# A change to a kernel

A Trainium2 kernel in Tile. Each change is traced through the code before it is run; then its result is given, and at the end why.

## The inputs

From the reference program:

~~~python
D_MODEL = 1024
BATCH = 1
SEQ = 512
DEPTH = 1
CHUNK = 64
Q_BLOCK = 128
N_MEM = 256
HEAD_DIM = 64
A_HEADS = 4
A_QK_DIM = HEAD_DIM
A_V_DIM = 2 * HEAD_DIM
B_HEADS = 8
B_DIM = HEAD_DIM
B_LEFT_CHUNKS = 8
B_BAND = B_LEFT_CHUNKS + 1
REL_CLIP = 128
C_HEADS = 4
C_DIM = 128
D_FF = 2816
ROPE_THETA = 10000.0
EPS = 1e-6
NEG = -1e30
N_BRANCH = 3
A_Q = A_HEADS * 2 * A_QK_DIM
A_V = A_HEADS * A_V_DIM
B_W = B_HEADS * B_DIM
C_W = C_HEADS * C_DIM
BRANCH_W = 512
IN_COLS = 2 * A_Q + A_V + 3 * B_W + C_W
kernel_name = "hybrid_streaming_diff_chunk_mem_layer"
_first_inputs = setup_inputs
_narrow_inputs = setup_inputs
~~~

The reference program's inputs, by name, type and shape:

~~~text
x: float32 [1, 512, 1024]
mem: float32 [1, 256, 1024]
ffn1_norm: float32 [1, 1024]
ffn1_wg: float32 [1, 1024, 2816]
ffn1_wu: float32 [1, 1024, 2816]
ffn1_wd: float32 [1, 2816, 1024]
mix_norm: float32 [1, 1024]
w_in: float32 [1, 1024, 3584]
a_q_norm: float32 [1, 64]
a_k_norm: float32 [1, 64]
a_lambda: float32 [1, 4, 64]
a_sub_norm: float32 [1, 128]
b_q_norm: float32 [1, 64]
b_k_norm: float32 [1, 64]
b_rel_bias: float32 [1, 8, 257]
mem_norm: float32 [1, 1024]
w_mem_kv: float32 [1, 1024, 1024]
c_q_norm: float32 [1, 128]
c_k_norm: float32 [1, 128]
w_gate: float32 [1, 1024, 3072]
b_gate: float32 [1, 3072]
w_branch: float32 [1, 3, 512, 1024]
w_out: float32 [1, 1024, 1024]
ffn2_norm: float32 [1, 1024]
ffn2_wg: float32 [1, 1024, 2816]
ffn2_wu: float32 [1, 1024, 2816]
ffn2_wd: float32 [1, 2816, 1024]
final_norm: float32 [1, 1024]
~~~

## The kernel

This version passes the check below.

~~~python
import math
from contextlib import ExitStack
import numpy as np
import concourse.bass as bass
import concourse.tile as tile
from concourse import mybir
from concourse.masks import make_identity
from concourse._compat import with_exitstack
F32 = mybir.dt.float32
F32R = mybir.dt.float32r
AF = mybir.ActivationFunctionType
ALU = mybir.AluOpType
AX = mybir.AxisListType
PSUM = bass.MemoryType.PSUM
P = 128
D = 1024
S = 512
NT = S // P
ND = D // P
DFF = 2816
NF = DFF // P
NM = 256
NMT = NM // P
EPS = 1e-6
NEG = -1e30
AHEAD = 600
LAMBDA_INIT = 0.8 - 0.6 * math.exp(-0.3 * 0)
C_SCALE = 128 ** -0.5
@with_exitstack
def layer_kernel(ctx: ExitStack, tc: tile.TileContext, a: dict, out: bass.AP):
    nc = tc.nc
    base = ctx.enter_context(tc.tile_pool(name="base", bufs=1))
    pp = ctx.enter_context(tc.tile_pool(name="pp", bufs=1, space=PSUM, reuse_waits="tile"))
    BANKS = {"s": 2, "g": 2, "p": 1, "o": 1, "t": 2}
    def f32(ap):
        return ap.bitcast(F32)
    def bank(tag):
        return pp.tile([P, 512], F32, tag=tag, name="ps_" + tag, bufs=BANKS[tag])
    turn = [0]
    def pair():
        tags = (("s", "s"), ("g", "g"), ("p", "o"))[turn[0] % 3]
        turn[0] += 1
        return [bank(t) for t in tags]
    def buf4k(name):
        return base.tile([P, 1024], F32, tag="raw", name=name, bufs=5)
    def split(raw, hi, lo):
        nc.scalar.copy(out=hi, in_=raw)
        nc.vector.tensor_tensor(out=lo, in0=raw, in1=f32(hi), op=ALU.subtract)
    norm_pool = [None]
    def scratch(name):
        pool, tag, bufs = norm_pool[0]
        return pool.tile([P, 1024], F32, tag=tag, name=name, bufs=bufs)
    def load(src, n):
        raw = buf4k("wraw")[:, :n]
        dst = raw
        if len(src.shape) == 3:
            dst = raw.rearrange("p (a b) -> p a b", a=src.shape[1])
        nc.sync.dma_start(out=dst, in_=src)
        return raw
    def weight(src, n, pool=None, tags=("whi", "wlo"), bufs=4):
        raw = load(src, n)
        hi, lo = ((pool or base).tile([P, 1024], F32R, tag=t, name=t, bufs=bufs)[:, :n] for t in tags)
        split(raw, hi, lo)
        return hi, lo
    def mm3(ps, st, mv, first, last):
        nc.tensor.matmul(ps, lhsT=st[0], rhs=mv[0], start=first, stop=False)
        nc.tensor.matmul(ps, lhsT=st[0], rhs=mv[1], start=False, stop=False)
        return nc.tensor.matmul(ps, lhsT=st[1], rhs=mv[0], start=False, stop=last)
    def tiny(name, n=8, bufs=4):
        return base.tile([P, 8], F32, tag="y_" + name, name=name, bufs=bufs)[:, :n]
    def rsqrt(ms, who=""):
        n = ms.shape[-1]
        rs = tiny("rs" + who, n)
        nc.gpsimd.tensor_tensor(out=rs, in0=ms, in1=mhalf[:, :n], op=ALU.pow)
        return rs
    def rsqrt_mean(ss, n, inv, who):
        ms = tiny("ms" + who, n)
        nc.vector.tensor_scalar(out=ms, in0=ss, scalar1=inv, scalar2=EPS, op0=ALU.mult, op1=ALU.add)
        return rsqrt(ms, who)
    def load_gain(name):
        g = scratch("gain")
        nc.sync.dma_start(out=g, in_=a[name].partition_broadcast(P))
        return g
    def square_half(src, dump, ss):
        nc.scalar.activation(out=dump, in_=src, func=AF.Square, scale=1.0 / 32.0, accum_out=ss)
    def norm_half(xn, src, rs, gain, dh):
        d = slice(dh * 512, dh * 512 + 512)
        nc.vector.scalar_tensor_tensor(out=xn[:, d], in0=src[:, d], scalar=rs, in1=gain[:, d],
                                       op0=ALU.mult, op1=ALU.mult)
    def transpose_half(xn, hh, hl, t, dh):
        ps = bank("t")
        for k in range(4):
            c = (dh * 4 + k) * P
            nc.tensor.transpose(ps[:, k * P:(k + 1) * P], xn[:, c:c + P], ident)
        cols = slice(t * P, (t + 1) * P)
        split(ps.rearrange("p (k t) -> p k t", k=4), hh[:, dh * 4:dh * 4 + 4, cols], hl[:, dh * 4:dh * 4 + 4, cols])
    def norm_T(src, ss, gain, h, t):
        ms = tiny("ms", 1)
        nc.vector.tensor_scalar(out=ms, in0=ss[:, 0:1], scalar1=EPS, scalar2=ss[:, 1:2], op0=ALU.add, op1=ALU.add)
        rs = rsqrt(ms)
        xn = scratch("xn")
        for dh in range(2):
            norm_half(xn, src, rs, gain, dh)
            transpose_half(xn, h[0], h[1], t, dh)
    def rows_T(src, gain, h, t):
        ss = tiny("ss", 2)
        dump = scratch("sq")
        for dh in range(2):
            d = slice(dh * 512, dh * 512 + 512)
            square_half(src[:, d], dump[:, d], ss[:, dh:dh + 1])
        norm_T(src, ss, gain, h, t)
    def new_hT():
        hh = base.tile([P, ND, S], F32R, tag="hh", name="hh")
        hl = base.tile([P, ND, S], F32R, tag="hl", name="hl")
        return hh, hl
    memp = tc.tile_pool(name="memp", bufs=1, reuse_waits="tile")
    mem_pool = memp.__enter__()
    norm_pool[0] = (mem_pool, "norm", 3)
    x_dram = nc.dram_tensor("x_mid", (S, D), F32, kind="Internal").ap()
    x_sb = base.tile([P, NT, D], F32, tag="xy", name="x_sb")
    x_v = a["x"].rearrange("(t p) d -> p t d", p=P)
    for t in range(NT):
        nc.sync.dma_start(out=x_sb[:, t, :], in_=x_v[:, t, :])
        if t == 0:
            gain1 = load_gain("ffn1_norm")
    ident = base.tile([P, P], F32, name="ident")
    make_identity(nc, ident)
    identr = base.tile([P, P], F32R, name="identr")
    nc.vector.tensor_copy(out=identr, in_=ident)
    mhalf = base.tile([P, 8], F32, name="mhalf")
    nc.vector.memset(mhalf, -0.5)
    def add_product(x_sb, stat, nk, w, scale, after=None, rest_tags=None):
        chunks = [(k, min(2, nk - k)) for k in range(0, nk, 2)]
        ntail = 3
        sss = {}
        for dh in range(2):
            d = slice(dh * 512, dh * 512 + 512)
            acc = pair() + pair()
            def chunk(c, *where):
                k0, n = c
                src = w[k0 * P:(k0 + n) * P, d].rearrange("(k p) d -> p k d", p=P)
                return weight(src, n * 512, *where)
            def mms(t, c, wc):
                k0, n = c
                for k in range(n):
                    mm3(acc[t], stat(k0 + k, t), (wc[0][:, k * 512:k * 512 + 512], wc[1][:, k * 512:k * 512 + 512]),
                        k0 + k == 0, k0 + k == nk - 1)
            for c in chunks[:-ntail]:
                wc = chunk(c)
                for t in range(NT):
                    mms(t, c, wc)
            where = [(base, rest_tags, 2)] * 2 + [()] if rest_tags else [()] * ntail
            rest = [(c, chunk(c, *wh)) for c, wh in zip(chunks[-ntail:], where)]
            for t in range(NT):
                for c, wc in rest:
                    mms(t, c, wc)
                nc.vector.scalar_tensor_tensor(out=x_sb[:, t, d], in0=acc[t], scalar=scale, in1=x_sb[:, t, d],
                                               op0=ALU.mult, op1=ALU.add)
                if after:
                    if dh == 0:
                        sss[t] = tiny("sst", 2)
                    square_half(x_sb[:, t, d], acc[t], sss[t][:, dh:dh + 1])
                    if dh == 1:
                        after(t, sss[t])
    def ffn(pre, x_sb, h, after, between=None):
        w1 = a[pre + "_w1"]
        wd = a[pre + "_wd"]
        hh, hl = h
        nf = NF // 2
        with tc.tile_pool(name=pre, bufs=1, reuse_waits="tile") as fp:
            for half in range(2):
                f0 = half * nf
                gt = []
                def up_mm(ps, w, c0, c1):
                    for k in range(ND):
                        o = slice(k * P, (k + 1) * P)
                        mm3(ps[:, c0:c1], (w[0][:, o], w[1][:, o]), (hh[:, k, c0:c1], hl[:, k, c0:c1]),
                            k == 0, k == ND - 1)
                def finish(ps_g, ps_u):
                    sg = fp.tile([P, S], F32, tag="sg", name="sg", bufs=2)
                    nc.scalar.activation(out=sg, in_=ps_g, func=AF.Silu)
                    pr = fp.tile([P, S], F32, tag="pr", name="pr", bufs=2)
                    nc.vector.tensor_tensor(out=pr, in0=sg, in1=ps_u, op=ALU.mult)
                    gh = fp.tile([P, S], F32R, tag="gh", name="gh", bufs=nf)
                    gl = fp.tile([P, S], F32R, tag="gl", name="gl", bufs=nf)
                    split(pr, gh, gl)
                    gt.append((gh, gl))
                ft = 0
                while ft < nf:
                    group = 2 if half == 0 and ft == 0 else 1
                    ws, pss = [], []
                    for i in range(group):
                        ws.append([weight(w1[f0 + ft + i, j], 1024) for j in range(2)])
                        pss.append(pair())
                    for c0, c1 in [(0, 256), (256, 512)] if group == 2 else [(0, 512)]:
                        for i in range(group):
                            for j in range(2):
                                up_mm(pss[i][j], ws[i][j], c0, c1)
                    for i in range(group):
                        finish(*pss[i])
                    ft += group
                def stat(k, t):
                    return tuple(g[:, t * P:(t + 1) * P] for g in gt[k])
                add_product(x_sb, stat, nf, wd[f0 * P:(f0 + nf) * P, :], 0.5, after if half else None)
                if half == 0 and between:
                    between()
    mT = [mem_pool.tile([P, ND, NM], F32R, name=n) for n in ("mh", "ml")]
    def mem_rows():
        gain = load_gain("mem_norm")
        for t in range(NMT):
            mt = scratch("mt")
            nc.sync.dma_start(out=mt, in_=a["mem"][t * P:(t + 1) * P, :])
            rows_T(mt, gain, mT, t)
    h1 = new_hT()
    for t in range(NT):
        rows_T(x_sb[:, t, :], gain1, h1, t)
    mix_in = {}
    def row_mix(t, ss):
        if t == 0:
            mix_in["g"] = load_gain("mix_norm")
            mix_in["h"] = new_hT()
        norm_T(x_sb[:, t, :], ss, mix_in["g"], mix_in["h"], t)
        nc.sync.dma_start(out=x_dram[t * P:(t + 1) * P, :], in_=x_sb[:, t, :])
    ffn("ffn1", x_sb, h1, row_mix, between=mem_rows)
    h2 = mix_in["h"]
    def heads(ap, n):
        return ap.rearrange("p (h d) -> p h d", h=n)
    def rows_product(acc, actT, w, c0, **where):
        for c in range(4):
            wc = weight(w[c * 256:(c + 1) * 256, c0:c0 + 512].rearrange("(k p) n -> p k n", p=P), 1024, **where)
            for t, ps in enumerate(acc):
                for j in range(2):
                    k, o = 2 * c + j, slice(j * 512, j * 512 + 512)
                    mm3(ps, tuple(m[:, k, t * P:(t + 1) * P] for m in actT), (wc[0][:, o], wc[1][:, o]),
                        k == 0, k == ND - 1)
        return acc
    def head_norm(src, dst, sq):
        nh, hd = src.shape[1], src.shape[2]
        nc.scalar.activation(out=sq, in_=src, func=AF.Square)
        ss = tiny("hss", nh)
        nc.vector.tensor_reduce(out=ss, in_=sq, axis=AX.X, op=ALU.add)
        rs = rsqrt_mean(ss, nh, 1.0 / hd, "h")
        nc.vector.tensor_tensor(out=dst, in0=src, in1=rs.unsqueeze(2).broadcast_to([P, nh, hd]), op=ALU.mult)
    def norm4(ps, yn, sq, gain):
        head_norm(heads(ps, 4), heads(yn, 4), heads(sq, 4))
        v = heads(yn, 4)
        nc.vector.tensor_tensor(out=v, in0=v, in1=gain.unsqueeze(1).broadcast_to([P, 4, 128]), op=ALU.mult)
        return yn
    def split_heads(ps, dst, cols):
        for h in range(4):
            split(ps[:, h * P:(h + 1) * P], dst[h][0][:, cols], dst[h][1][:, cols])
    def heads_T(yn, dst, cols):
        ps = bank("t")
        for h in range(4):
            nc.tensor.transpose(ps[:, h * P:(h + 1) * P], yn[:, h * P:(h + 1) * P], ident)
        split_heads(ps, dst, cols)
    mem_w = dict(pool=mem_pool, tags=("mwh", "mwl"), bufs=2)
    gck = mem_pool.tile([P, P], F32, name="gck")
    nc.sync.dma_start(out=gck, in_=a["c_k_norm"].partition_broadcast(P))
    mkT = [base.tile([P, 4, NM], F32R, tag="w4", name=n, bufs=2) for n in ("mkh", "mkl")]
    mk_ps = rows_product([bank("s") for _ in range(NMT)], mT, a["w_mem_kv"], 0, **mem_w)
    for t in range(NMT):
        yn = mem_pool.tile([P, 512], F32, tag="mk", name="mk", bufs=3)
        sq = mem_pool.tile([P, 512], F32, tag="mk", name="mksq", bufs=3)
        heads_T(norm4(mk_ps[t], yn, sq, gck), [(mkT[0][:, h, :], mkT[1][:, h, :]) for h in range(4)],
                slice(t * P, (t + 1) * P))
    cq_ps = rows_product([bank(t) for t in ("g", "g", "p", "o")], h2, a["w_in"], 3072)
    mv_ps = rows_product([bank("s") for _ in range(NMT)], mT, a["w_mem_kv"], 512, **mem_w)
    mv = base.tile([P, NMT, 512], F32, tag="kx", name="mv", bufs=2)
    for t in range(NMT):
        nc.scalar.copy(out=mv[:, t, :], in_=mv_ps[t])
    memp.__exit__(None, None, None)
    norm_pool[0] = (base, "raw", 5)
    y_sb = base.tile([P, ND, S], F32, tag="xy", name="y_sb")
    mix = tc.tile_pool(name="mix", bufs=1, reuse_waits="tile")
    mp = mix.__enter__()
    def bcast(name, src, n):
        g = mp.tile([P, n], F32, name=name)
        nc.sync.dma_start(out=g, in_=src.partition_broadcast(P))
        return g
    gcq = bcast("gcq", a["c_q_norm"], 128)
    gsub = bcast("gsub", a["a_sub_norm"], 128)
    nc.vector.tensor_scalar(out=gsub, in0=gsub, scalar1=1.0 - LAMBDA_INIT, scalar2=None, op0=ALU.mult)
    gb = mp.tile([P, 2, 64], F32, name="gb")
    ga = mp.tile([P, 2, 64], F32, name="ga")
    for g, pre in ((ga, "a"), (gb, "b")):
        nc.sync.dma_start(out=g[:, 0, :], in_=a[pre + "_q_norm"].partition_broadcast(P))
        nc.sync.dma_start(out=g[:, 1, :], in_=a[pre + "_k_norm"].partition_broadcast(P))
        nc.vector.tensor_scalar(out=g[:, 0, :], in0=g[:, 0, :], scalar1=0.125, scalar2=None, op0=ALU.mult)
    cg = mp.tile([P, NT, 2, 64], F32, name="cg")
    sg = mp.tile([P, NT, 2, 64], F32, name="sg")
    rope = a["rope"].rearrange("(t p) c j -> p t c j", p=P)
    for c in range(2):
        nc.sync.dma_start(out=cg[:, :, c, :], in_=rope[:, :, 0, :])
        nc.sync.dma_start(out=sg[:, :, c, :], in_=rope[:, :, 1, :])
        nc.gpsimd.tensor_tensor(out=cg[:, :, c, :], in0=cg[:, :, c, :],
                                in1=ga[:, c, :].unsqueeze(1).broadcast_to([P, NT, 64]), op=ALU.mult)
        for hf in range(2):
            o, i = slice(hf * 32, hf * 32 + 32), slice(32 - hf * 32, 64 - hf * 32)
            nc.gpsimd.tensor_tensor(out=sg[:, :, c, o], in0=sg[:, :, c, o],
                                    in1=ga[:, c, i].unsqueeze(1).broadcast_to([P, NT, 32]), op=ALU.mult)
    la = mp.tile([P, 2, 2, 64], F32, tag="y2", name="la", bufs=2)
    nc.sync.dma_start(out=la, in_=a["a_lambda"].rearrange("(u v) d -> u v d", u=2).partition_broadcast(P))
    lp = mp.tile([P, 2, 64], F32, tag="yb", name="lp", bufs=1)
    nc.vector.tensor_tensor(out=lp, in0=la[:, :, 0, :], in1=la[:, :, 1, :], op=ALU.mult)
    le = mp.tile([P, 4], F32, name="le")
    nc.vector.tensor_reduce(out=le[:, 0:2], in_=lp, axis=AX.X, op=ALU.add)
    nc.scalar.activation(out=le[:, 0:2], in_=le[:, 0:2], func=AF.Exp)
    nlam = le[:, 2:3]
    nc.vector.tensor_scalar(out=nlam, in0=le[:, 1:2], scalar1=-LAMBDA_INIT, scalar2=le[:, 0:1],
                            op0=ALU.add, op1=ALU.subtract)
    hb = mp.tile([P, 24], F32, name="hb")
    with nc.allow_non_contiguous_dma(reason="3072 words, once"):
        nc.sync.dma_start(out=hb, in_=a["b_gate"].rearrange("(n p) -> p n", p=P))
    nc.vector.tensor_scalar(out=hb, in0=hb, scalar1=0.5, scalar2=None, op0=ALU.mult)
    def p_tile(name):
        return mp.tile([P, 512], F32, tag="p", name=name, bufs=4)
    def pT_tile(name):
        return mp.tile([P, 512], F32, tag="pT", name=name, bufs=2)
    def proj_rows(ps, chunks, t, n):
        cols = slice(t * P, (t + 1) * P)
        for k in range(ND):
            w = chunks[k // 2]
            o = slice((k % 2) * n, (k % 2) * n + n)
            mm3(ps[:, :n], (h2[0][:, k, cols], h2[1][:, k, cols]), (w[0][:, o], w[1][:, o]), k == 0, k == ND - 1)
            yield
    def new_oT(name):
        return (mp.tile([P, S], F32R, tag="oh", name=name + "h", bufs=9),
                mp.tile([P, S], F32R, tag="ol", name=name + "l", bufs=9))
    def p_transposed(pt, n):
        ps = bank("t")
        for j in range(n):
            nc.tensor.transpose(ps[:, j * P:(j + 1) * P], pt[:, j * P:(j + 1) * P], ident)
        pT = pT_tile("pT")
        nc.scalar.copy(out=pT[:, :n * P], in_=ps[:, :n * P])
        return pT
    class MemStep:
        cq = [new_oT("cq") for _ in range(4)]
        def __init__(self, i):
            self.i = i
            self.qs = slice(i * P, (i + 1) * P)
        def proj(self):
            yn = mp.tile([P, 512], F32, tag="fh" if self.i < 2 else "fl", name="yn", bufs=2)
            sq = mp.tile([P, 512], F32, tag="gt", name="sq", bufs=2)
            self.yn = norm4(cq_ps[self.i], yn, sq, gcq)
        def qt(self):
            heads_T(self.yn, self.cq, self.qs)
        def sc(self):
            qs = self.qs
            self.sum = tiny("sum", 4)
            self.pts = []
            for hp in range(2):
                s_ps = bank("s")
                sv = heads(s_ps, 2)
                for j in range(2):
                    h = 2 * hp + j
                    mm3(sv[:, j, :], tuple(v[:, qs] for v in self.cq[h]), (mkT[0][:, h, :], mkT[1][:, h, :]), True, True)
                nm = tiny("nm", 2)
                nc.vector.tensor_reduce(out=nm, in_=sv, axis=AX.X, op=ALU.max, negate=True)
                nc.vector.tensor_scalar(out=nm, in0=nm, scalar1=C_SCALE, scalar2=None, op0=ALU.mult)
                pt = p_tile("p")
                for j in range(2):
                    h = 2 * hp + j
                    nc.scalar.activation(out=heads(pt, 2)[:, j, :], in_=sv[:, j, :], func=AF.Exp, scale=C_SCALE,
                                         bias=nm[:, j:j + 1], accum_out=self.sum[:, h:h + 1])
                self.pts.append(pt)
        def pt(self):
            self.pT = [p_transposed(pt, 4) for pt in self.pts]
        def pv(self):
            self.o = bank("g")
            for hp, pT in enumerate(self.pT):
                for j in range(4):
                    h, m = 2 * hp + j // NMT, j % NMT
                    hs = slice(h * P, (h + 1) * P)
                    nc.tensor.matmul(self.o[:, hs], lhsT=pT[:, j * P:(j + 1) * P], rhs=mv[:, m, hs],
                                     start=m == 0, stop=m == NMT - 1)
            nc.vector.reciprocal(out=self.sum, in_=self.sum)
            self.ot_sb = mp.tile([P, 512], F32, tag="fl", name="ot", bufs=2)
            nc.vector.tensor_tensor(out=heads(self.ot_sb, 4), in0=heads(self.o, 4),
                                    in1=self.sum.unsqueeze(2).broadcast_to([P, 4, P]), op=ALU.mult)
        def ot(self):
            ps = bank("t")
            for h in range(4):
                nc.tensor.transpose(ps[:, h * P:(h + 1) * P], self.ot_sb[:, h * P:(h + 1) * P], ident)
            split_heads(ps, oc, self.qs)
    class Unit:
        def __init__(self, u, oT):
            self.u, self.isa, self.oT = u, u < 4, oT
            self.ws = None
        def start(self):
            self.ws = [weight(a["w_u"][self.u, c], 768) for c in range(4)]
            self.qk = mp.tile([P, 4, S], F32R, tag="qk", name="qk", bufs=2)
            self.kx = base.tile([P, 2, S], F32R, tag="kx", name="kx", bufs=2)
            self.v = mp.tile([P, NT, P], F32, tag="vt", name="vt", bufs=2)
            if not self.isa:
                self.wb = base.tile([P, 2, 512], F32, tag="w4", name="wb", bufs=2)
                for c in range(2):
                    nc.sync.dma_start(out=self.wb[:, c, :], in_=a["relb"][(self.u - 4) * 2 + c])
                nc.gpsimd.memset(self.wb[0:64, :, 448:512], NEG)
    class UnitStep:
        def __init__(self, unit, i):
            self.un, self.i = unit, i
            self.qs = slice(i * P, (i + 1) * P)
        def proj(self):
            un, t = self.un, self.i
            if t == 0:
                un.start()
            ps = bank("p")
            yield from proj_rows(ps, un.ws, t, 384)
            with tc.high_priority(offset=AHEAD):
                x = heads(ps[:, 0:256], 4)
                sq = mp.tile([P, 4, 64], F32, tag="squ", name="squ", bufs=1)
                nc.scalar.activation(out=sq, in_=x, func=AF.Square)
                nc.scalar.copy(out=un.v[:, t, :], in_=ps[:, 256:384])
                ss = tiny("hss", 4)
                nc.vector.tensor_reduce(out=ss, in_=sq, axis=AX.X, op=ALU.add)
                rs = rsqrt_mean(ss, 4, 1.0 / 64, "h")
                y2 = mp.tile([P, 4, 64], F32, tag="y2", name="y2", bufs=2)
                xq, y2q = (v.rearrange("p (g c) d -> p g c d", g=2) for v in (x, y2))
                def rep(tab):
                    return tab.unsqueeze(2).broadcast_to([P, 2, 2, tab.shape[-1]])
                if un.isa:
                    yb = mp.tile([P, 4, 64], F32, tag="yb", name="yb", bufs=1)
                    ybq = yb.rearrange("p (g c) d -> p g c d", g=2)
                    for hf in range(2):
                        o, i = slice(hf * 32, hf * 32 + 32), slice(32 - hf * 32, 64 - hf * 32)
                        nc.vector.tensor_tensor(out=ybq[:, :, :, o], in0=xq[:, :, :, i], in1=rep(sg[:, t, :, o]),
                                                op=ALU.mult)
                    nc.vector.tensor_tensor(out=y2q, in0=xq, in1=rep(cg[:, t, :, :]), op=ALU.mult)
                    nc.vector.tensor_tensor(out=y2, in0=y2, in1=yb, op=ALU.add)
                else:
                    nc.vector.tensor_tensor(out=y2q, in0=xq, in1=rep(gb), op=ALU.mult)
                nc.vector.tensor_tensor(out=y2, in0=y2, in1=rs.unsqueeze(2).broadcast_to([P, 4, 64]), op=ALU.mult)
                hl = mp.tile([P, 4, 3, 64], F32R, tag="hl3", name="hl3", bufs=2)
                nc.scalar.copy(out=hl[:, :, 0, :], in_=y2)
                nc.vector.tensor_tensor(out=hl[:, :, 1, :], in0=y2, in1=f32(hl[:, :, 0, :]), op=ALU.subtract)
                nc.scalar.copy(out=hl[:, 2:4, 2, :], in_=y2[:, 2:4, :])
            self.hl = hl
        def qt(self):
            un, hl, qs = self.un, self.hl, self.qs
            p1 = bank("t")
            for c in range(4):
                nc.tensor.transpose(p1[:, c * P:(c + 1) * P].bitcast(F32R),
                                    hl[:, c, 0:2, :].rearrange("p a b -> p (a b)"), identr)
            nc.scalar.copy(out=un.qk[:, :, qs], in_=heads(p1, 4))
            p2 = bank("t")
            for c in range(2):
                nc.tensor.transpose(p2[:, c * P:(c + 1) * P].bitcast(F32R),
                                    hl[:, 2 + c, 1:3, :].rearrange("p a b -> p (a b)"), identr)
            nc.vector.tensor_copy(out=un.kx[:, :, qs], in_=heads(p2[:, 0:256], 2))
        def sc(self):
            un, i, qs = self.un, self.i, self.qs
            nk = (i + 1) * P
            self.pts = []
            self.sum = tiny("sum", 2)
            for c in range(2):
                s_ps = bank("s")
                q = un.qk[:, c, qs]
                for j, k in enumerate((un.qk[:, 2 + c, :nk], un.kx[:, c, :nk])):
                    out_ = s_ps[:, :nk]
                    if i == 0:
                        k, out_ = k.unsqueeze(1).broadcast_to([P, 2, P]), heads(s_ps[:, :256], 2)
                    nc.tensor.matmul(out_, lhsT=q, rhs=k, start=j == 0, stop=j == 1)
                pt = p_tile("p")[:, :nk]
                self.pts.append(pt)
                nm = tiny("nm", 1)
                src = s_ps[:, :nk]
                if un.isa:
                    nc.vector.memset(s_ps[0:64, nk - 64:nk], NEG)
                else:
                    nc.vector.tensor_tensor(out=pt, in0=src, in1=un.wb[:, c, 512 - nk:512], op=ALU.add)
                    src = pt
                nc.vector.tensor_reduce(out=nm, in_=src, axis=AX.X, op=ALU.max, negate=True)
                nc.scalar.activation(out=pt, in_=src, func=AF.Exp, bias=nm, accum_out=self.sum[:, c:c + 1])
            self.rr = tiny("rr", 2)
            nc.vector.reciprocal(out=self.rr, in_=self.sum)
            if un.isa:
                cf = tiny("cf", 1)
                nc.vector.tensor_scalar(out=cf, in0=self.rr[:, 1:2], scalar1=self.sum[:, 0:1], scalar2=nlam,
                                        op0=ALU.mult, op1=ALU.mult)
                p0, p1 = self.pts
                nc.vector.scalar_tensor_tensor(out=p0, in0=p1, scalar=cf, in1=p0, op0=ALU.mult, op1=ALU.add)
                self.pts = [p0]
        def pt(self):
            self.pT = [p_transposed(pt, self.i + 1) for pt in self.pts]
        def pv(self):
            un, i = self.un, self.i
            self.o = o = bank("o")
            for c, pT in enumerate(self.pT):
                vs = slice(0, 128) if un.isa else slice(c * 64, c * 64 + 64)
                for j in range(i + 1):
                    nc.tensor.matmul(o[:, vs], lhsT=pT[:, j * P:(j + 1) * P], rhs=un.v[:, j, vs],
                                     start=j == 0, stop=j == i)
            self.ot_sb = ot = mp.tile([P, P], F32, tag="ot", name="ot", bufs=2)
            o, rr = o[:, 0:P], self.rr
            if un.isa:
                ss = tiny("oss", 1)
                nc.scalar.activation(out=ot, in_=o, func=AF.Square, scale=rr[:, 0:1], accum_out=ss)
                rs = rsqrt_mean(ss, 1, 1.0 / P, "o")
                nc.vector.tensor_tensor(out=rs, in0=rs, in1=rr[:, 0:1], op=ALU.mult)
                nc.vector.scalar_tensor_tensor(out=ot, in0=o, scalar=rs, in1=gsub, op0=ALU.mult, op1=ALU.mult)
            else:
                nc.vector.tensor_tensor(out=heads(ot, 2), in0=heads(o, 2),
                                        in1=rr.unsqueeze(2).broadcast_to([P, 2, 64]), op=ALU.mult)
        def ot(self):
            un = self.un
            ps = self.o[:, P:2 * P]
            nc.tensor.transpose(ps, self.ot_sb, ident)
            split(ps, un.oT[0][:, self.qs], un.oT[1][:, self.qs])
    def gate_pieces(n, oT, done=None):
        for d in range(ND):
            g_ps = bank("g")
            for piece in range(2):
                raw = load(a["w_gb"][n, d, piece], 768)
                hi = mp.tile([P, 768], F32R, tag="fh", name="fh", bufs=2)
                lo = mp.tile([P, 768], F32R, tag="fl", name="fl", bufs=2)
                split(raw, hi, lo)
                for j in range(6):
                    k = piece * 6 + j
                    w = (hi[:, j * P:(j + 1) * P], lo[:, j * P:(j + 1) * P])
                    if k < ND:
                        mm3(g_ps, w, (h2[0][:, k, :], h2[1][:, k, :]), k == 0, k == ND - 1)
                        if k == ND - 1:
                            gt = mp.tile([P, S], F32, tag="gt", name="gt", bufs=2)
                            nc.scalar.activation(out=gt, in_=g_ps, func=AF.Tanh, scale=0.5,
                                                 bias=hb[:, n * ND + d:n * ND + d + 1])
                            b_ps = bank("g")
                    else:
                        k -= ND
                        mm3(b_ps, w, oT[k], k == 0, k == 3)
                    if j < 5:
                        yield
                if piece:
                    y = y_sb[:, d, :]
                    if n == 2:
                        nc.vector.scalar_tensor_tensor(out=y, in0=gt, scalar=1.0, in1=b_ps, op0=ALU.add, op1=ALU.mult)
                    else:
                        nc.vector.scalar_tensor_tensor(out=gt, in0=gt, scalar=1.0, in1=b_ps, op0=ALU.add, op1=ALU.mult)
                        nc.gpsimd.tensor_tensor(out=y, in0=y, in1=gt, op=ALU.add)
                    if done:
                        done(d)
                yield
    def advance(gen, n):
        for _ in range(n):
            next(gen, None)
    oc = [new_oT("oc") for _ in range(4)]
    nxt = {"qt": "sc", "sc": "pt", "pt": "pv", "pv": "ot"}
    todo = {(kind, stage): [] for kind in "cu" for stage in ("qt", "sc", "pt", "pv", "ot")}
    def due(kind, stage, most=NT):
        steps = todo[kind, stage][:most]
        del todo[kind, stage][:most]
        for st in steps:
            with tc.high_priority(offset=AHEAD):
                getattr(st, stage)()
            if stage in nxt:
                todo[kind, nxt[stage]].append(st)
    def born(kind, step):
        todo[kind, "qt"].append(step)
    def run_both(step):
        pr = step.proj()
        advance(pr, 2)
        due("u", "ot")
        due("c", "ot")
        advance(pr, 1)
        due("c", "sc", most=1)
        advance(pr, 1)
        due("u", "pt")
        advance(pr, 2)
        due("u", "qt")
        advance(pr, 3)
        due("c", "qt", most=2)
        due("u", "pv")
        due("u", "sc")
        due("c", "pt")
        due("c", "pv")
        born("u", step)
    def run(step, fill):
        pr = step.proj() if step else iter(())
        if not step:
            pr, fill = fill, fill
        advance(pr, 2)
        due("u", "ot")
        due("c", "ot")
        due("c", "sc")
        advance(pr, 2)
        due("u", "pt")
        advance(pr, 2)
        due("u", "qt")
        advance(pr, 3 if step else 2)
        due("c", "pt")
        advance(fill, 1)
        due("u", "sc")
        advance(fill, 1)
        due("u", "pv")
        due("c", "pv")
        advance(fill, 4)
        if step:
            born("u", step)
    yT = []
    def y_done(d):
        if d % 4 == 0 and d:
            yT.extend(zip(*[[v[:, j, :] for j in range(4)] for v in
                            [mp.tile([P, 4, S], F32R, tag="qk", name=n, bufs=2) for n in ("yh", "yl")]]))
        elif d < 4:
            yT.append(new_oT("y"))
        yh, yl = yT[d]
        nc.scalar.mul(out=yh, in_=y_sb[:, d, :], mul=0.5)
        nc.vector.scalar_tensor_tensor(out=yl, in0=y_sb[:, d, :], scalar=0.5, in1=f32(yh),
                                       op0=ALU.mult, op1=ALU.subtract)
    def fillers():
        yield from gate_pieces(2, oc)
        yield from gate_pieces(0, oa)
        yield from gate_pieces(1, ob, y_done)
    oa, ob = [], []
    fill = fillers()
    with tc.manual_schedule(engines={mybir.EngineType.PE}):
        for i in range(NT):
            step = MemStep(i)
            step.proj()
            born("c", step)
        for u in range(8):
            o = oa if u < 4 else ob
            o.append(new_oT("o"))
            un = Unit(u, o[u % 4])
            for i in range(NT):
                if u == 0:
                    run_both(UnitStep(un, i))
                else:
                    run(UnitStep(un, i), fill)
        for _ in range(3):
            run(None, fill)
        for _ in fill:
            pass
    x_sb = base.tile([P, NT, D], F32, tag="xy", name="x_sb")
    for t in range(NT):
        nc.sync.dma_start(out=x_sb[:, t, :], in_=x_dram[t * P:(t + 1) * P, :])
    ffn_in = {}
    def row_ffn(t, ss):
        if t == 0:
            ffn_in["g"] = load_gain("ffn2_norm")
            ffn_in["h"] = new_hT()
        norm_T(x_sb[:, t, :], ss, ffn_in["g"], ffn_in["h"], t)
    add_product(x_sb, lambda k, t: tuple(v[:, t * P:(t + 1) * P] for v in yT[k]), ND, a["w_out"], 1.0,
                row_ffn, rest_tags=("kx", "w4"))
    mix.__exit__(None, None, None)
    gf = []
    def row_out(t, ss):
        if t == 0:
            gf.append(load_gain("final_norm"))
        ms = tiny("ms", 1)
        nc.vector.tensor_scalar(out=ms, in0=ss[:, 0:1], scalar1=EPS, scalar2=ss[:, 1:2], op0=ALU.add, op1=ALU.add)
        rs = rsqrt(ms)
        xn = scratch("xn")
        for dh in range(2):
            d = slice(dh * 512, dh * 512 + 512)
            norm_half(xn, x_sb[:, t, :], rs, gf[0], dh)
            nc.sync.dma_start(out=out[t * P:(t + 1) * P, d], in_=xn[:, d])
    ffn("ffn2", x_sb, ffn_in["h"], row_out)
def _rope_table():
    half = 32
    inv = np.float32(10000.0) ** (-np.arange(half, dtype=np.float32) / np.float32(half))
    ang = np.arange(S, dtype=np.float32)[:, None] * inv.astype(np.float32)[None, :]
    c, s = np.cos(ang).astype(np.float32), np.sin(ang).astype(np.float32)
    return np.ascontiguousarray(np.stack([np.concatenate([c, c], 1), np.concatenate([-s, s], 1)], 1))
def _layout(inputs):
    f = {k: np.asarray(v) for k, v in inputs.items()}
    c = np.ascontiguousarray
    r = {"x": c(f["x"][0]), "mem": c(f["mem"][0]), "rope": _rope_table()}
    for k in ("ffn1_norm", "mix_norm", "a_q_norm", "a_k_norm", "a_lambda", "a_sub_norm", "b_q_norm", "b_k_norm",
              "mem_norm", "w_mem_kv", "c_q_norm", "c_k_norm", "b_gate", "w_out", "ffn2_norm", "final_norm", "w_in",
              "ffn1_wd", "ffn2_wd"):
        r[k] = c(f[k][0])
    for pre in ("ffn1", "ffn2"):
        w = np.stack([f[pre + "_wg"][0], f[pre + "_wu"][0]])
        w = w.reshape(2, ND, P, NF, P).transpose(3, 0, 2, 1, 4)
        r[pre + "_w1"] = c(w).reshape(NF, 2, P, ND * P)
    w = f["w_in"][0][:, :3072].reshape(4, 2, P, 2, 3, 4, P)
    w = w.transpose(3, 5, 0, 2, 1, 4, 6)
    r["w_u"] = c(w).reshape(8, 4, P, 768)
    w = f["w_gate"][0].reshape(ND, P, 3, ND, P).transpose(2, 3, 1, 0, 4)
    b = f["w_branch"][0].reshape(3, 4, P, ND, P).transpose(0, 3, 2, 1, 4)
    w = np.concatenate([w, b], axis=3).reshape(3, ND, P, 2, 768)
    r["w_gb"] = c(w.transpose(0, 1, 3, 2, 4))
    idx = np.minimum(np.arange(P)[:, None] - np.arange(512)[None, :] + 384, 128) + 128
    r["relb"] = c(f["b_rel_bias"][0][:, idx])
    return r
def kernel(**inputs):
    import concourse.bacc as bacc
    from concourse.bass_utils import run_bass_kernel_spmd
    nc = bacc.Bacc("TRN2", target_bir_lowering=False, num_devices=1, dynamic_dma_scratch_size=1024)
    arrays, aps = {}, {}
    for name, v in _layout(inputs).items():
        arrays[f"in_{name}"] = v
        aps[name] = nc.dram_tensor(f"in_{name}", v.shape, mybir.dt.from_np(v.dtype), kind="ExternalInput").ap()
    out = nc.dram_tensor("out", (S, D), F32, kind="ExternalOutput").ap()
    with tile.TileContext(nc, schedule_with_timeline_sim=True) as tc:
        layer_kernel(tc, aps, out)
    r = run_bass_kernel_spmd(nc, [arrays], core_ids=[0])
    return r.results[0]["out"].reshape(1, S, D)
~~~

## The check

Each version is built for the chip and then run in the instruction-level simulator with its race detector on. The run must end, and the outputs must be finite and agree with the reference within bounds. A version can fail by a data race, a semaphore race, a deadlock, NaN or inf, wrong values, a read of memory that it has not written, or a refusal by the build. The simulator fills memory that was never written with NaN and refuses most reads of bytes that still belong to an earlier tile. Tile gives a tile its slot at its first write; tiles of one tag take their slots in the order in which the code first writes them, while other ready work may be reordered; a deadlock over slots is found when the kernel is built.

## Change 1, to the kernel above

~~~diff
--- before.py
+++ after.py
@@ -246,14 +246,11 @@
         v = heads(yn, 4)
         nc.vector.tensor_tensor(out=v, in0=v, in1=gain.unsqueeze(1).broadcast_to([P, 4, 128]), op=ALU.mult)
         return yn
-    def split_heads(ps, dst, cols):
-        for h in range(4):
-            split(ps[:, h * P:(h + 1) * P], dst[h][0][:, cols], dst[h][1][:, cols])
     def heads_T(yn, dst, cols):
         ps = bank("t")
         for h in range(4):
             nc.tensor.transpose(ps[:, h * P:(h + 1) * P], yn[:, h * P:(h + 1) * P], ident)
-        split_heads(ps, dst, cols)
+        split(heads(ps, 4), dst[0][:, :, cols], dst[1][:, :, cols])
     mem_w = dict(pool=mem_pool, tags=("mwh", "mwl"), bufs=2)
     gck = mem_pool.tile([P, P], F32, name="gck")
     nc.sync.dma_start(out=gck, in_=a["c_k_norm"].partition_broadcast(P))
@@ -262,9 +259,8 @@
     for t in range(NMT):
         yn = mem_pool.tile([P, 512], F32, tag="mk", name="mk", bufs=3)
         sq = mem_pool.tile([P, 512], F32, tag="mk", name="mksq", bufs=3)
-        heads_T(norm4(mk_ps[t], yn, sq, gck), [(mkT[0][:, h, :], mkT[1][:, h, :]) for h in range(4)],
-                slice(t * P, (t + 1) * P))
-    cq_ps = rows_product([bank(t) for t in ("g", "g", "p", "o")], h2, a["w_in"], 3072)
+        heads_T(norm4(mk_ps[t], yn, sq, gck), mkT, slice(t * P, (t + 1) * P))
+    cq_ps = rows_product([bank(t) for t in ("p", "o", "g", "g")], h2, a["w_in"], 3072)
     mv_ps = rows_product([bank("s") for _ in range(NMT)], mT, a["w_mem_kv"], 512, **mem_w)
     mv = base.tile([P, NMT, 512], F32, tag="kx", name="mv", bufs=2)
     for t in range(NMT):
@@ -301,7 +297,7 @@
                                     in1=ga[:, c, i].unsqueeze(1).broadcast_to([P, NT, 32]), op=ALU.mult)
     la = mp.tile([P, 2, 2, 64], F32, tag="y2", name="la", bufs=2)
     nc.sync.dma_start(out=la, in_=a["a_lambda"].rearrange("(u v) d -> u v d", u=2).partition_broadcast(P))
-    lp = mp.tile([P, 2, 64], F32, tag="yb", name="lp", bufs=1)
+    lp = mp.tile([P, 2, 64], F32, tag="yb", name="lp", bufs=2)
     nc.vector.tensor_tensor(out=lp, in0=la[:, :, 0, :], in1=la[:, :, 1, :], op=ALU.mult)
     le = mp.tile([P, 4], F32, name="le")
     nc.vector.tensor_reduce(out=le[:, 0:2], in_=lp, axis=AX.X, op=ALU.add)
@@ -325,8 +321,8 @@
             mm3(ps[:, :n], (h2[0][:, k, cols], h2[1][:, k, cols]), (w[0][:, o], w[1][:, o]), k == 0, k == ND - 1)
             yield
     def new_oT(name):
-        return (mp.tile([P, S], F32R, tag="oh", name=name + "h", bufs=9),
-                mp.tile([P, S], F32R, tag="ol", name=name + "l", bufs=9))
+        return (mp.tile([P, 4, S], F32R, tag="oh", name=name + "h", bufs=2),
+                mp.tile([P, 4, S], F32R, tag="ol", name=name + "l", bufs=2))
     def p_transposed(pt, n):
         ps = bank("t")
         for j in range(n):
@@ -335,7 +331,7 @@
         nc.scalar.copy(out=pT[:, :n * P], in_=ps[:, :n * P])
         return pT
     class MemStep:
-        cq = [new_oT("cq") for _ in range(4)]
+        cq = new_oT("cq")
         def __init__(self, i):
             self.i = i
             self.qs = slice(i * P, (i + 1) * P)
@@ -354,7 +350,7 @@
                 sv = heads(s_ps, 2)
                 for j in range(2):
                     h = 2 * hp + j
-                    mm3(sv[:, j, :], tuple(v[:, qs] for v in self.cq[h]), (mkT[0][:, h, :], mkT[1][:, h, :]), True, True)
+                    mm3(sv[:, j, :], tuple(v[:, h, qs] for v in self.cq), (mkT[0][:, h, :], mkT[1][:, h, :]), True, True)
                 nm = tiny("nm", 2)
                 nc.vector.tensor_reduce(out=nm, in_=sv, axis=AX.X, op=ALU.max, negate=True)
                 nc.vector.tensor_scalar(out=nm, in0=nm, scalar1=C_SCALE, scalar2=None, op0=ALU.mult)
@@ -382,7 +378,7 @@
             ps = bank("t")
             for h in range(4):
                 nc.tensor.transpose(ps[:, h * P:(h + 1) * P], self.ot_sb[:, h * P:(h + 1) * P], ident)
-            split_heads(ps, oc, self.qs)
+            split(heads(ps, 4), oc[0][:, :, self.qs], oc[1][:, :, self.qs])
     class Unit:
         def __init__(self, u, oT):
             self.u, self.isa, self.oT = u, u < 4, oT
@@ -409,7 +405,7 @@
             yield from proj_rows(ps, un.ws, t, 384)
             with tc.high_priority(offset=AHEAD):
                 x = heads(ps[:, 0:256], 4)
-                sq = mp.tile([P, 4, 64], F32, tag="squ", name="squ", bufs=1)
+                sq = mp.tile([P, 4, 64], F32, tag="squ", name="squ", bufs=2)
                 nc.scalar.activation(out=sq, in_=x, func=AF.Square)
                 nc.scalar.copy(out=un.v[:, t, :], in_=ps[:, 256:384])
                 ss = tiny("hss", 4)
@@ -420,7 +416,7 @@
                 def rep(tab):
                     return tab.unsqueeze(2).broadcast_to([P, 2, 2, tab.shape[-1]])
                 if un.isa:
-                    yb = mp.tile([P, 4, 64], F32, tag="yb", name="yb", bufs=1)
+                    yb = mp.tile([P, 4, 64], F32, tag="yb", name="yb", bufs=2)
                     ybq = yb.rearrange("p (g c) d -> p g c d", g=2)
                     for hf in range(2):
                         o, i = slice(hf * 32, hf * 32 + 32), slice(32 - hf * 32, 64 - hf * 32)
@@ -491,7 +487,7 @@
                 for j in range(i + 1):
                     nc.tensor.matmul(o[:, vs], lhsT=pT[:, j * P:(j + 1) * P], rhs=un.v[:, j, vs],
                                      start=j == 0, stop=j == i)
-            self.ot_sb = ot = mp.tile([P, P], F32, tag="ot", name="ot", bufs=2)
+            self.ot_sb = ot = mp.tile([P, P], F32, tag="ot", name="ot", bufs=3)
             o, rr = o[:, 0:P], self.rr
             if un.isa:
                 ss = tiny("oss", 1)
@@ -506,7 +502,7 @@
             un = self.un
             ps = self.o[:, P:2 * P]
             nc.tensor.transpose(ps, self.ot_sb, ident)
-            split(ps, un.oT[0][:, self.qs], un.oT[1][:, self.qs])
+            split(ps, *(v[:, un.u % 4, self.qs] for v in un.oT))
     def gate_pieces(n, oT, done=None):
         for d in range(ND):
             g_ps = bank("g")
@@ -527,7 +523,7 @@
                             b_ps = bank("g")
                     else:
                         k -= ND
-                        mm3(b_ps, w, oT[k], k == 0, k == 3)
+                        mm3(b_ps, w, tuple(v[:, k, :] for v in oT), k == 0, k == 3)
                     if j < 5:
                         yield
                 if piece:
@@ -543,7 +539,7 @@
     def advance(gen, n):
         for _ in range(n):
             next(gen, None)
-    oc = [new_oT("oc") for _ in range(4)]
+    oc = new_oT("oc")
     nxt = {"qt": "sc", "sc": "pt", "pt": "pv", "pv": "ot"}
     todo = {(kind, stage): [] for kind in "cu" for stage in ("qt", "sc", "pt", "pv", "ot")}
     def due(kind, stage, most=NT):
@@ -559,51 +555,47 @@
     def run_both(step):
         pr = step.proj()
         advance(pr, 2)
-        due("u", "ot")
         due("c", "ot")
         advance(pr, 1)
+        due("c", "pt")
         due("c", "sc", most=1)
         advance(pr, 1)
+        due("u", "ot")
         due("u", "pt")
         advance(pr, 2)
         due("u", "qt")
+        due("c", "qt")
         advance(pr, 3)
-        due("c", "qt", most=2)
+        due("c", "pv")
         due("u", "pv")
         due("u", "sc")
-        due("c", "pt")
-        due("c", "pv")
         born("u", step)
-    def run(step, fill):
-        pr = step.proj() if step else iter(())
-        if not step:
-            pr, fill = fill, fill
+    def run(step, fill, n):
+        pr = step.proj() if step else fill
         advance(pr, 2)
         due("u", "ot")
         due("c", "ot")
-        due("c", "sc")
         advance(pr, 2)
         due("u", "pt")
+        due("c", "pt")
         advance(pr, 2)
         due("u", "qt")
         advance(pr, 3 if step else 2)
-        due("c", "pt")
+        due("c", "pv")
         advance(fill, 1)
         due("u", "sc")
         advance(fill, 1)
         due("u", "pv")
-        due("c", "pv")
-        advance(fill, 4)
+        advance(fill, n - 2)
         if step:
             born("u", step)
     yT = []
     def y_done(d):
-        if d % 4 == 0 and d:
-            yT.extend(zip(*[[v[:, j, :] for j in range(4)] for v in
-                            [mp.tile([P, 4, S], F32R, tag="qk", name=n, bufs=2) for n in ("yh", "yl")]]))
-        elif d < 4:
+        if d == 0:
             yT.append(new_oT("y"))
-        yh, yl = yT[d]
+        if d == 4:
+            yT.append([mp.tile([P, 4, S], F32R, tag="qk", name=n, bufs=2) for n in ("yh", "yl")])
+        yh, yl = (v[:, d % 4, :] for v in yT[d // 4])
         nc.scalar.mul(out=yh, in_=y_sb[:, d, :], mul=0.5)
         nc.vector.scalar_tensor_tensor(out=yl, in0=y_sb[:, d, :], scalar=0.5, in1=f32(yh),
                                        op0=ALU.mult, op1=ALU.subtract)
@@ -611,24 +603,28 @@
         yield from gate_pieces(2, oc)
         yield from gate_pieces(0, oa)
         yield from gate_pieces(1, ob, y_done)
-    oa, ob = [], []
-    fill = fillers()
     with tc.manual_schedule(engines={mybir.EngineType.PE}):
         for i in range(NT):
             step = MemStep(i)
             step.proj()
             born("c", step)
+        due("c", "qt", most=2)
+        oa = new_oT("oa")
         for u in range(8):
-            o = oa if u < 4 else ob
-            o.append(new_oT("o"))
-            un = Unit(u, o[u % 4])
+            if u == 1:
+                fill = gate_pieces(2, oc)
+            if u == 4:
+                ob = new_oT("ob")
+                fill = gate_pieces(0, oa)
+            un = Unit(u, oa if u < 4 else ob)
             for i in range(NT):
                 if u == 0:
                     run_both(UnitStep(un, i))
                 else:
-                    run(UnitStep(un, i), fill)
+                    run(UnitStep(un, i), fill, 8 if u < 4 else 6)
+        fill = gate_pieces(1, ob, y_done)
         for _ in range(3):
-            run(None, fill)
+            run(None, fill, 2)
         for _ in fill:
             pass
     x_sb = base.tile([P, NT, D], F32, tag="xy", name="x_sb")
@@ -640,7 +636,7 @@
             ffn_in["g"] = load_gain("ffn2_norm")
             ffn_in["h"] = new_hT()
         norm_T(x_sb[:, t, :], ss, ffn_in["g"], ffn_in["h"], t)
-    add_product(x_sb, lambda k, t: tuple(v[:, t * P:(t + 1) * P] for v in yT[k]), ND, a["w_out"], 1.0,
+    add_product(x_sb, lambda k, t: tuple(v[:, k % 4, t * P:(t + 1) * P] for v in yT[k // 4]), ND, a["w_out"], 1.0,
                 row_ffn, rest_tags=("kx", "w4"))
     mix.__exit__(None, None, None)
     gf = []
~~~

### Trace

1. The hunks in order.
 - `split_heads` is removed. `heads_T` does one 3-D `split` into `dst[0][:, :, cols]`.
 - `mkT` is passed whole. The `cq_ps` banks become p, o, g, g.
 - `yb`, `squ`: bufs 1 to 2. `ot`: 2 to 3.
 - `new_oT`: nine `[P, S]` slots per tag become two `[P, 4, S]` slots.
 - `cq`, `oc`, `oa` and `ob` become one hi/lo pair each and y two, indexed by head, unit or `d % 4`.
 - `run_both` and `run` reorder the `due` calls, and `run` takes a fill count `n`.
 - `fillers()` is no longer used. `gate_pieces(2, oc)` starts at u=1, `gate_pieces(0, oa)` at u=4 and `gate_pieces(1, ob, y_done)` after u=7.
 - `add_product` reads `yT[k // 4]`.

2. Space. Tags oh and ol go from 9 x 2 KiB to 2 x 8 KiB each, so 4 KiB less per partition. `yb` and `squ` add 1 KiB each and `ot` adds 512 bytes. The total falls.

3. Operand shapes. `heads(ps, 4)` is [128, 4, 128], and `oc[0][:, :, self.qs]` and `mkT[0][:, :, cols]` are [128, 4, 128]. The later dims step along the partition only. The ScalarE copy and the VectorE subtract have one PSUM input each. The matmul operands `v[:, k, :]` are [128, 512]. All are legal.

4. Do two oh/ol slots suffice? The first-write order is cq (qt 0), oc (c ot 0), oa (u ot of unit 0), ob, y. By hand: c0 and c1 qt come before u=0. At u0 i0: c0 sc, then c2 and c3 qt. At i1: c0 pt, c1 sc, c0 pv. At i2: c0 ot, c1 pt, c2 sc, c1 pv. At i3: c1 ot, c2 pt, `due("c", "sc", most=1)` runs c3 sc, the last read of cq, and only then `due("u", "ot")` writes oa. So oa inherits cq's slot, and the wait is satisfied by work earlier on PE.

5. Is oc finished before ob needs its slot? `gate_pieces` yields 6 per piece and 12 per d, so 96 in all. Units 1 to 3 make 12 runs of 1+1+6 = 8 advances, 96 exactly. After the last yield no work is left. The slot is free for unit 4.

6. Is oc complete when read? Within one d, next calls 1 to 6 do piece 0, 7 and 8 do k=6 and 7, and 9 to 12 read `oT` at k=0 to 3. At u1 i0 calls 1 to 8 run. c2 ot, c3 pt and c3 pv are also in that run. At u1 i1 `due("c", "ot")` runs c3 ot before call 9. All four column blocks are written first, so this closes.

7. Tag pT (2 slots) under the new order. At u1 i0, u pt of u0.2 takes one slot, and c pt of c3 needs two. Its second copy waits and holds one "t" bank. `due("u", "qt")` then uses the other "t" bank twice in turn. c pv reads `pT[0]` for hp=0 first, which frees a slot for `pT[1]`. At u0 i2 the u pT waits for c1 pv, again holding one "t" bank. With slots taken from whichever is free, PE advances.

8. Tag fl. At u1 i0 `ot_sb` of c3 is still live, since its transpose comes at i1. The `lo` of piece 0 takes the other slot, and the `lo` of piece 1 (call 7, same run) needs a slot before that transpose. Piece 0's `lo` is last read by call 6, earlier on PE, so its slot comes free. A strict rotation of slots would lock here, but slots come from a free pool. No cycle is shown.

9. The same question as step 6 for oa: is `oa` complete when `gate_pieces(0, oa)` first reads head 3? A unit step born at the end of run r has qt and sc in r+1, pt and pv in r+2, and ot in r+3, since `due("u", "ot")` stands near the head of a run and pv near its end.
 - u3.3 is born at u3 i3. At u4 i0: qt and sc. At u4 i1: pt and pv. At u4 i2: ot.
 - ot does `split(ps, *(v[:, un.u % 4, self.qs] for v in un.oT))`, with `un.u % 4` = 3 and `qs` = 384:512.

10. The fill counts for u=4 follow. `run(..., 8 if u < 4 else 6)` gives 1+1+4 = 6 calls per run. At u4 i0 calls 1 to 6 (piece 0, k=0 to 5) run. At u4 i1: call 7, sc, call 8, pv, then `advance(fill, n - 2)` makes calls 9 to 12. Call 12 is piece 1, j=5, `k -= ND` gives 3, and `mm3(b_ps, w, tuple(v[:, k, :] for v in oT), ...)` reads `oa[:, 3, 0:512]`.

11. Are columns 384:512 of head 3 written by then? u3.0 and u3.1 are done, and u3.2's ot ran at the head of u4 i1. u3.3's ot is traced one run later, at u4 i2. So the code reads 384:512 before it writes them. Tile takes dependencies from program order, so this read has no earlier write to wait for; the later split becomes a write after a read. PE is under `manual_schedule`, so the matmul stands before the u3.3 transpose on PE whatever the other engines do.

12. What do those bytes hold? oa took the slot that cq had (step 4), and cq was fully written. Columns 384:512 of head 3 therefore still belong to cq. Before the change, `fillers` ran gate 2's 96 calls over 16 runs at 6 each, u=1 to 4, and gate 0 began only at u=5, so that distance existed; the new start at u=4 removes it.

13. The same fault for `ob`. After u=7, `run(None, fill, 2)` makes 2+2+2+2+1+1 = 10 calls. The second such run opens with calls 11 and 12, so call 12 reads `ob[:, 3, :]` before u7.2's ot (after those two calls) and before u7.3's ot (third run). This one is later.

14. The y tiles. y's pair takes oa's slot after gate 0's 96 calls (16 runs x 6). `yT[0]` and `yT[1]` are written for d=0 to 7 before `add_product`. This closes.

15. Weighing. The read at call 12 in u4 i1 is fixed by trace order and happens on every schedule, and it meets bytes of an earlier tile, which the simulator refuses. A slot deadlock in steps 7 and 8 would need a rotating allocation and is only possible. The forecast is a failing read in `gate_pieces(0, oa)`, d=0, k=3.

Verdict before the run: it reads memory that it has not written, or goes out of bounds (chance of passing: 4 in 100).

### Result

The version read memory that it had not written, or went out of bounds.

~~~text
RuntimeError: Attempt to read data for sbuf tensor oah_3108 (id: 444) accessed memory that's potentially conflicting with
  - cqh_3044 (line 324, id: 420)
~~~

## Trying a fix

Steps 10 to 13 already found it: `oah_3108` is `oa`, read at head 3 by call 12 of gate 0 in u4 i1, in the slot of `cqh_3044`. A repair must put u3.3's ot before that call, and u7.3's before gate 1's call 12.

~~~diff
--- before.py
+++ after.py
@@ -613,8 +613,7 @@
         for u in range(8):
             if u == 1:
-                fill = gate_pieces(2, oc)
+                fill = fillers()
             if u == 4:
                 ob = new_oT("ob")
-                fill = gate_pieces(0, oa)
             un = Unit(u, oa if u < 4 else ob)
             for i in range(NT):
@@ -622,6 +621,5 @@
                     run_both(UnitStep(un, i))
                 else:
-                    run(UnitStep(un, i), fill, 8 if u < 4 else 6)
-        fill = gate_pieces(1, ob, y_done)
+                    run(UnitStep(un, i), fill, 8 if u < 4 else 5)
         for _ in range(3):
             run(None, fill, 2)
~~~

Gate 2 still ends with unit 3, so `ob` gets its slot. Gate 0 makes 5 + 5 calls before u4 i2, where u3.3's ot precedes call 11. After u7, 96 - 80 = 16 calls remain; 22 calls precede u7.3's ot, so gate 1 has made only 6. No space is added. The risk left is a hidden slot deadlock over pT, "t" or fl, which the hand count does not show. Chance of passing: 80 in 100.

The patched version passed the check.

The run confirms that the read is gone and that no slot deadlock hid behind it. It tests no hunk alone, and the version was not run on a chip. The patch cures the fault at both places, `oa` and `ob`, by moving the reads behind the writes. It gives up one fill call in each run of units 4 to 7 and the separate start of each gate.

## Why change 1 failed

The rule, from the trace and the message: a tile's bytes must be written earlier in the order traced than any read of them that the simulator checks. Before the change the chain of fillers together with its counts protected these lines: six calls per run from unit 1 put the start of gate 0 at unit 5, and left calls of gate 0 for the tail before gate 1. The chain alone would not have been enough in the patch. With 8 calls per run in units 1 to 3 and 6 in units 4 to 7, a chain starts gates 0 and 1 at the same places as change 1 does. The cut from 6 calls to 5 moves the reads of `oa` and leaves 16 calls of gate 0, and the chain carries those calls into the tail, ahead of gate 1.

A chip would be harmed (not run): PE keeps its order, and the Trainium skill's TensorE page has matmuls complete in program order, so stale cq values would enter the product.

The trace in hindsight. Steps 9 to 11 decided it, and step 12 named the owner of the slot.

Step 13's second fault, on `ob`, was mended before any run met it.

Steps 7 and 8 rested on slots being taken from whichever is free. The kernel was built and simulated, so no slot deadlock was found there.

To carry over. When a consumer pipeline is started earlier or its calls per run change, count the run in which it first reads the last producer's block against the run of that block's final stage, above all when the new tile inherits a fully written slot.
